# A change to a kernel

A Trainium2 kernel in raw Bass. Each change is traced through the code before it is run; then its result is given, and at the end why.

## The inputs

From the reference program:

~~~python
D_MODEL = 2048
BATCH = 1
SEQ = 128
DEPTH = 1
DEC_BATCH = 1
DEC_SEQ = 128
PAST_LEN = 128
GRID_W = 64
NORM_EPS = 1e-6
M_HEADS = 4
M_QK = 128
M_V = 256
M_CHUNK = 64
M_QK_W = M_HEADS * M_QK
M_V_W = M_HEADS * M_V
M_GATES = 4 * M_HEADS
A_HEADS = 16
A_KV = 4
A_GROUP = A_HEADS // A_KV
A_HD = 64
A_Q_W = A_HEADS * A_HD
A_KV_W = A_KV * A_HD
WINDOW = 128
ROPE_THETA = 10000.0
D_FF = 5632
N_MOD = 9
IN_SIZES = (M_QK_W, M_QK_W, M_V_W, M_V_W, M_GATES, A_Q_W, A_KV_W, A_KV_W, D_MODEL, D_MODEL)
IN_COLS = 2 * M_QK_W + 2 * M_V_W + M_GATES + A_Q_W + 2 * A_KV_W + 2 * D_MODEL
kernel_name = 'hybrid_mlstm_swa_flow_step'
~~~

The reference program's inputs, by name, type and shape:

~~~text
x_prompt: float32 [1, 128, 2048]
x_sample: float32 [1, 128, 2048]
cache_attn_k: float32 [1, 1, 128, 4, 64]
cache_attn_v: float32 [1, 1, 128, 4, 64]
state_mlstm_C: float32 [1, 1, 2, 4, 256, 128]
state_mlstm_n: float32 [1, 1, 2, 4, 128]
state_mlstm_m: float32 [1, 1, 2, 4]
c: float32 [1, 2048]
c_ctx: float32 [2048]
ada_w: float32 [1, 2048, 18432]
ada_b: float32 [1, 18432]
norm_ffn1_w: float32 [1, 2048]
ffn1_wi: float32 [1, 2048, 11264]
ffn1_wo: float32 [1, 5632, 2048]
norm_mix_w: float32 [1, 2048]
w_in: float32 [1, 2048, 8720]
mlstm_gate_b: float32 [1, 16]
mlstm_norm_w: float32 [1, 1024]
attn_q_norm_w: float32 [1, 64]
attn_k_norm_w: float32 [1, 64]
attn_sink: float32 [1, 16]
w_proj_m: float32 [1, 1024, 2048]
w_proj_a: float32 [1, 1024, 2048]
w_out: float32 [1, 2048, 2048]
norm_ffn2_w: float32 [1, 2048]
ffn2_wi: float32 [1, 2048, 11264]
ffn2_wo: float32 [1, 5632, 2048]
~~~

## The kernel

This version passes the check below. Parts that the changes do not touch are left out, as marked.

~~~python
from contextlib import ExitStack
import numpy as np
import concourse.bass as bass
from concourse import mybir
F32 = mybir.dt.float32
F32R = mybir.dt.float32r
ALU = mybir.AluOpType
ACT = mybir.ActivationFunctionType
AX = mybir.AxisListType
P = 128
D = 2048
KD = D // P
GROUPS = 2
CTX, LAT = 0, 1
TOK = GROUPS * P
CH = 512
NCH = D // CH
D_FF = 5632
FCH = D_FF // CH
MH, MQK, MV = 4, 128, 256
AH, AKV, HD = 16, 4, 64
NMOD = 9
EPS = 1e-6
GRID_W = 64
NEG = -3.0e38
IN_GATES = 2 * MH * MQK + 2 * MH * MV
VW = MV + 1
ZQ, ZK, ZV = 0, MH * MQK, 2 * MH * MQK
ZO = ZV + MH * VW
ZAQ = ZO + MH * MV
ZAK = ZAQ + AH * HD
ZAV = ZAK + AKV * HD
ZW = ZAV + AKV * HD
ZCH = (ZW - MH) // CH
NG = 4 * MH
IN_GM = ZCH * CH + NG
U_F1 = 0
FFN_UNITS = 16 + (FCH - 1) * 24 + 8
U_IN = U_F1 + FFN_UNITS
U_MERGE = U_IN + 8 * ZCH
U_OUT = U_MERGE + 24 * NCH
U_F2 = U_OUT + 8 * NCH
U_END = U_F2 + FFN_UNITS
AHEAD = 3
RAW, SPL = 4, 4
SH1, SC1, G1, SH2, SC2, G2, SH3, SC3, G3 = range(NMOD)
ADA_PRE = 8
C_ID, C_TRI, C_MASK, C_COS, C_SIN, C_SEL, C_TWO = 0, 128, 384, 640, 704, 768, 800
C_W = 816
# ... lines 50 to 71 left out
    def __init__(self, eng, sem):
        self.eng, self.sem, self.n = eng, sem, 0
    def __call__(self, *instructions):
        for ins in instructions:
            self.n += 1
            ins.then_inc(self.sem, 1)
        self.eng.wait_ge(self.sem, self.n)
def build(nc, I, O):
    ctx = ExitStack()
    with ctx:
        def sem(name):
            return ctx.enter_context(nc.semaphore(name))
        def sems(name, n):
            return [sem(f"{name}{i}") for i in range(n)]
        BASE = (nc.sbuf_base + 63) // 64 * 64
        top = [BASE]
        def place(name, shape, dt=F32, at=None):
            if at is not None:
                top[0] = at
            size = 4 * int(np.prod(shape[1:]))
            t = nc.alloc_sbuf_tensor_at(name, shape, dt, offset=top[0])
            top[0] += (size + 31) // 32 * 32
            assert top[0] <= 229344, (name, top[0])
            return t
        x = place("x", [P, GROUPS, D])
        xT_hi = place("xT_hi", [P, KD, TOK], F32R)
        xT_lo = place("xT_lo", [P, KD, TOK], F32R)
# ... lines 99 to 108 left out
        ROWS = top[0]
# ... lines 110 to 112 left out
        SLOT = top[0]
        acc = place("acc", [P, GROUPS, D])
        AFTER_ACC = top[0]
# ... lines 116 to 120 left out
        Z = place("Z", [P, GROUPS, ZW], at=SLOT)
        SCR = top[0]
        ada_w_sb = place("ada_w_sb", [P, 4, 4, CH])
        AFTER_ADA = top[0]
# ... lines 125 to 129 left out
        AFTER_ROWS = top[0]
        wg_raw = place("wg_raw", [P, KD, NG])
        wg = place("wg", [P, KD, 2, NG], F32R)
        AFTER_WG = top[0]
# ... lines 134 to 136 left out
        END = top[0]
        cache_k = place("cache_k", [P, AKV * HD])
        cache_v = place("cache_v", [P, AKV * HD])
        MN = top[0]
# ... lines 141 to 146 left out
        NC = 2 * GROUPS * MH
# ... lines 148 to 161 left out
        NM = top[0]
# ... lines 163 to 166 left out
        CT = place("CT", [P, 2 * MH, MV + 1], at=SCR + 16480)
# ... lines 168 to 182 left out
        sgm = place("sgm", [P, GROUPS, CH], at=SLOT)
# ... lines 184 to 186 left out
        ps = nc.alloc_psum_tensor("ps", [P, 8, CH], F32)
        gate_dram = nc.dram_tensor("gate_dram", (3, KD, GROUPS, P), F32).ap()
        ident = cst[:, C_ID:C_ID + P]
        raw_landed = sems("raw_landed", RAW)
        hi_ready, lo_ready, units_done = sem("hi_ready"), sem("lo_ready"), sem("units_done")
# ... lines 192 to 218 left out
        qk_ps, mb_ps, decays_ready, sT_ready, sv_ps, sv_copied, inter_ps, inter_added = (
            sem("qk_ps"), sem("mb_ps"), sem("decays_ready"), sem("sT_ready"), sem("sv_ps"), sem("sv_copied"),
            sem("inter_ps"), sem("inter_added"))
# ... lines 222 to 234 left out
        sgm_ready, sga_ready, gm_used, ga_used, mix_ready = (
            sem("sgm_ready"), sem("sga_ready"), sem("gm_used"), sem("ga_used"), sem("mix_ready"))
        mixT_ps, mixT_hi_ready, mixT_lo_ready = sem("mixT_ps"), sem("mixT_hi_ready"), sem("mixT_lo_ready")
        state_stored, kv_stored, sink_arg = sem("state_stored"), sem("kv_stored"), sem("sink_arg")
        def at_least(eng, s, v):
            if not isinstance(v, int) or v > 0:
                eng.wait_ge(s, v)
        blk = ctx.enter_context(nc.Block())
        @blk.sync
        def _(sp):
            sp.dma_start(cst[:], I["consts"]).then_inc(cst_landed, 16)
            for n, name in enumerate(("c_ctx", "c", "norm_ffn1_w", "norm_mix_w", "norm_ffn2_w")):
                src = I[name].rearrange("(k p) -> k p", p=P) if len(I[name].shape) == 1 else \
                    I[name].rearrange("a (k p) -> (a k) p", p=P)
                sp.dma_start(colrows[16 * n:16 * n + 16, :], src).then_inc(rows_landed, 16)
# ... lines 250 to 253 left out
            def tile(ts, tx, src):
                at_least(sp, lo_ready, 2 * (ts + tx) - 2 * RAW + 2)
                sp.dma_start(raw_w[:, ts % RAW, :, :], src).then_inc(raw_landed[ts % RAW], 16)
            def rows(w, q):
                return w[0].rearrange("(q k p) n -> q p k n", k=4, p=P)[q]
            def ffn(f, t0):
                wi, wo = I[f"ffn{f + 1}_wi"], I[f"ffn{f + 1}_wo"]
                def ffn_in(i, ts, tx):
                    for part in range(2):
                        for q in range(4):
                            tile(ts + 4 * part + q, tx, rows(wi, q)[:, :, bass.ds(i * CH + part * D_FF, CH)])
                def ffn_out(j, ts, tx):
                    src = wo[0].rearrange("(q k p) n -> p q k n", k=4, p=P)
                    for n in range(NCH):
                        s = src[:, bass.ds(j, 1), :, n * CH:(n + 1) * CH]
                        tile(ts + n, tx, s.rearrange("p a k n -> p (a k) n"))
# ... lines 270 to 283 left out
            with sp.Fori(0, NCH) as n:
                for q in range(4):
                    tile(U_MERGE // 2 + q, n * 12, rows(w_in, q)[:, :, bass.ds(n * CH + IN_GM, CH)])
                for q in range(4):
                    tile(U_MERGE // 2 + 4 + q, n * 12, rows(w_in, q)[:, :, bass.ds(n * CH + IN_GM + D, CH)])
                for q in range(2):
                    tile(U_MERGE // 2 + 8 + q, n * 12, rows(I["w_proj_m"], q)[:, :, bass.ds((n + n) * (CH // 2), CH)])
                for q in range(2):
                    tile(U_MERGE // 2 + 10 + q, n * 12, rows(I["w_proj_a"], q)[:, :, bass.ds((n + n) * (CH // 2), CH)])
            with sp.Fori(0, NCH) as n:
                for q in range(4):
# ... lines 295 to 304 left out
        def _(pool):
            pool.memset(acc[:], 0.0).then_inc(acc_done, 1)
            pool.wait_ge(ada_used, 4 * ADA_PRE + 4)
            def all_rows(ap, n):
                return ap.broadcast_to([P, n])
# ... lines 310 to 326 left out
            def gate_load(r):
                for g in range(GROUPS):
                    row = gate_dram[r].rearrange("(a k) g p -> g a k p", a=1)[g]
                    pool.dma_start(gate_bc[:, g, :].rearrange("q (k p) -> q k p", p=P),
                                   row.broadcast_to([P, KD, P])).then_inc(gate_landed, 16)
            def gate_store(r, at):
                pool.dma_start(gate_dram[r].rearrange("k g p -> (k g) p"), gate_rows[:, at, :]).then_inc(gate_stored, 16)
# ... lines 334 to 349 left out
            HN = AH + AKV
# ... lines 351 to 387 left out
            pool.memset(acc[:], 0.0).then_inc(acc_done, 1)
            pool.wait_ge(units_done, U_OUT)
            pool.wait_ge(gate_stored, 48)
            gate_load(1)
# ... lines 392 to 394 left out
        def _(pe):
            def ada_acc(c):
                at_least(pe, ada_rows_done, c)
                for q in range(4):
                    pe.wait_ge(ada_landed[q], 16 * (c + 1))
                    for j in range(4):
                        mm = pe.matmul(ps[32 * j:32 * j + 32, 6, :], ctile[:, 4 * q + j, :],
                                       ada_w_sb[:, q, j, :], start=(q == 0), stop=(q == 3))
                    mm.then_inc(ada_used, 1)
                    last = mm
            def ada_sel(c):
                pe.wait_ge(ada_rows_done, c + 1)
                at_least(pe, ada_cols_done, c)
                for b in range(4):
                    mm = pe.matmul(ps[32 * b:32 * b + 32, 7, 0:P], cst[:, C_SEL:C_SEL + 32],
                                   ada_rows_sb[:, b * P:(b + 1) * P], start=True, stop=True)
                mm.then_inc(ada_sel_done, 1)
            def ada_T(c):
                pe.wait_ge(ada_blk_ready, c + 1)
                pe.transpose(ps[:, 7, P:2 * P], ada_rows_sb[:, 0:P], ident).then_inc(ada_T_done, 1)
            def norm(s, banks=range(8)):
                pe.wait_ge(diag_ready, s + 1)
                for j in banks:
                    for b in range(2):
                        for g in range(GROUPS):
                            k = 2 * j + b
                            mm = pe.matmul(ps[:, j, b * TOK + g * P:b * TOK + (g + 1) * P],
                                           x[:, g, k * P:(k + 1) * P], diag[:, g, :], start=True, stop=True)
                    mm.then_inc(norm_ps, 1)
            def unit(us, ux, hi, lo, kb, banks, first, last):
                pe.wait_ge(lo_ready, us + ux + 1)
                slot = us % SPL
                for kk in range(2):
                    for g in range(GROUPS):
                        a_hi = hi[:, kb + kk, g * P:(g + 1) * P]
                        a_lo = lo[:, kb + kk, g * P:(g + 1) * P]
                        out = ps[:, banks + g, :]
                        pe.matmul(out, a_hi, w_hi[:, slot, kk, :], start=(first and kk == 0), stop=False)
                        pe.matmul(out, a_hi, w_lo[:, slot, kk, :], start=False, stop=False)
                        mm = pe.matmul(out, a_lo, w_hi[:, slot, kk, :], start=False, stop=(last and kk == 1))
                mm.then_inc(units_done, 1)
            def x_chunk(us, ux, banks, between=None, stage=None):
                for k in range(8):
                    if stage is not None:
                        pe.wait_ge(xT_lo_ready, 8 * stage + max(k + 1, 2))
                    unit(us + k, ux, xT_hi, xT_lo, 2 * k, banks, k == 0, k == 7)
                    if between:
                        between(k)
            def gate_T(vecs):
                for n, vec in enumerate(vecs):
                    mm = pe.transpose(ps[0:2 * KD, 7, n * P:(n + 1) * P],
                                      adacols[:, vec * KD:(vec + 1) * KD, :].rearrange("p k g -> p (k g)"), ident)
                mm.then_inc(gate_rows_ps, 1)
            def ffn(f, u0, stage):
                def ffn_in(i, us, ux, ada=None):
                    def g_between(k):
                        if ada is not None:
                            if k == 0:
                                ada_acc(ada)
                            if k == 2:
                                ada_sel(ada)
                            if k == 4:
                                ada_T(ada)
                            if k == 6:
                                pe.wait_ge(ada_cols_done, ada + 1)
                                gate_T((G1,))
                    def u_between(k):
                        if ada is not None:
                            if k == 4:
                                ada_acc(ada + 1)
                            if k == 6:
                                pe.wait_ge(gate_rows_ready, i)
                                ada_sel(ada + 1)
                            if k == 7:
                                ada_T(ada + 1)
                    first = isinstance(i, int)
                    if not first:
                        pe.wait_ge(silu_done, FCH * f + i)
                    x_chunk(us, ux, 0, g_between, stage if first else None)
                    if not first:
                        pe.wait_ge(h_done, FCH * f + i)
                        pe.wait_ge(acc_done, 45 * f + 4 * i - 3)
                    x_chunk(us + 8, ux, 2, u_between)
                def ffn_out(j, us, ux, epilogue=False):
                    for n in range(NCH):
                        banks = 4 if n % 2 == 0 else 2
                        if n == 0:
                            pe.wait_ge(hT_lo_ready, FCH * f + j + 1)
                        elif n == 1:
                            if epilogue:
                                pe.wait_ge(acc_done, 45 * f + 4 * j + 1)
                            else:
                                pe.wait_ge(h_done, FCH * f + j + 2)
                        else:
                            pe.wait_ge(acc_done, 45 * f + 4 * j + n)
                        for k in range(2):
                            unit(us + 2 * n + k, ux, hT_hi, hT_lo, 2 * k, banks, k == 0, k == 1)
                def h_transposes(i):
                    pe.wait_ge(h_done, FCH * f + i + 1)
                    if not isinstance(i, int):
                        pe.wait_ge(acc_done, 45 * f + 4 * i)
                    for b in range(4):
                        for g in range(GROUPS):
                            mm = pe.transpose(ps[:, 4 + b // 2, (b % 2) * TOK + g * P:(b % 2) * TOK + (g + 1) * P],
                                              h[:, g, b * P:(b + 1) * P], ident)
                    mm.then_inc(hT_ps, 1)
                ffn_in(0, u0, 0)
                h_transposes(0)
                with pe.Fori(1, FCH) as i:
                    ffn_in(i, u0 + 16, (i - 1) * 24, 2 * i + ADA_PRE - 2 if f == 0 else None)
                    ffn_out(i - 1, u0 + 32, (i - 1) * 24)
                    h_transposes(i)
# ... lines 507 to 521 left out
            def z_pair(c, ux):
                for m in range(2):
                    at_least(pe, z_copied, c + m - 1)
                    def between(k):
                        if k == 3:
                            ada_acc(c + m + 4 * G2 + 8)
                        if k == 5:
                            ada_sel(c + m + 4 * G2 + 8)
                        if k == 6:
                            ada_T(c + m + 4 * G2 + 8)
                    x_chunk(U_IN + 8 * m, ux, 2 * m, between, 1 if isinstance(c, int) and m == 0 else None)
            z_pair(0, 0)
            pe.wait_ge(wg_ready, 1)
            for k in range(KD):
                for half, xT in enumerate((xT_hi, xT_lo)):
                    mm = pe.matmul(ps[0:2 * NG, 4, 0:TOK], wg[:, k, :, :].rearrange("p a n -> p (a n)"), xT[:, k, :],
                                   start=(k + half == 0), stop=(k == KD - 1 and half == 1))
# ... lines 539 to 548 left out
            pe.wait_ge(z_copied, 7)
            x_chunk(U_IN + 64, 0, 0)
            pe.wait_ge(lf_ready, 1)
            for d in range(2):
# ... lines 553 to 588 left out
            def m_rows(i):
                d, g = i // 2, i % 2
                at_least(pe, decays_ready, i - 1)
                for hd in range(MH):
                    out = ps[:, 2 + i % 2, hd * P:(hd + 1) * P]
                    pe.matmul(out, ident, cst[:, C_MASK + d * P:C_MASK + (d + 1) * P], start=True, stop=False)
                    mm = pe.matmul(out, mcol[:, d, g * MH + hd:g * MH + hd + 1].to_broadcast([P, P]), ident,
                                   start=False, stop=True)
                mm.then_inc(mb_ps, 1)
            def sv(i):
                d, g = i // 2, i % 2
                pe.wait_ge(sT_ready, i + 1)
                for hd in range(MH):
                    n = 4 * i + hd
                    at_least(pe, sv_copied, n - 1)
                    pe.matmul(ps[:, 4 + n % 2, 0:VW], sT[:, i % 2, hd, :], Z[:, g, ZV + hd * VW:ZV + (hd + 1) * VW],
                              start=True, stop=True).then_inc(sv_ps, 1)
            pe.wait_ge(ones_ready, 1)
            for i in range(5):
                if i < 4:
                    m_rows(i)
                if i:
                    sv(i - 1)
            for n in range(2 * MH):
                d, hd = n // MH, n % MH
                at_least(pe, inter_added, n - 1)
                pe.matmul(ps[:, 6 + n % 2, 0:MV + 1], qkT[:, LAT, hd, :], CT[:, n, :], start=True, stop=True).then_inc(inter_ps, 1)
            pe.wait_ge(v_wk_ready, 2)
            pe.wait_ge(sv_copied, 16)
            for n in range(4):
                for j in range(4):
                    d, hd, a = n // 2, 2 * (n % 2) + j // 2, j % 2
                    mm = pe.matmul(ps[:, 2 + n, j * P:(j + 1) * P], v_wk[:, d, hd, a * P:(a + 1) * P],
                                   Z[:, CTX, ZK + hd * MQK:ZK + (hd + 1) * MQK], start=True, stop=True)
                mm.then_inc(state_ps, 1)
            for hd in range(MH):
                mm = pe.matmul(ps[0:2, 0, hd * P:(hd + 1) * P], wk[:, hd, :], Z[:, CTX, ZK + hd * MQK:ZK + (hd + 1) * MQK],
                               start=True, stop=True)
            mm.then_inc(state_ps, 1)
            pe.wait_ge(rope_done, 1)
            pe.wait_ge(state_copied, 3)
            pe.wait_ge(state_copied_act, 2)
            for n in range(4):
                g = n // 2
                for j in range(4):
                    o = ZAQ + (4 * (n % 2) + j) * P
                    mm = pe.transpose(ps[:, n, j * P:(j + 1) * P], Z[:, g, o:o + P], ident)
                mm.then_inc(atT_ps, 1)
            pe.wait_ge(k_dup_ready, 3)
            for n in range(3):
                pe.wait_ge(qT_copied, n + 1)
                for kv in range(AKV):
                    mm = pe.transpose(ps[:, n, kv * P:(kv + 1) * P], k_dup[:, n, kv, :, :].rearrange("p a d -> p (a d)"), ident)
                mm.then_inc(atT_ps, 1)
            def scores(i):
                at_least(pe, prob_ready, i - 1)
                if i < 4:
                    for j in range(2):
                        mm = pe.matmul(ps[:, i % 2, 256 * j:256 * (j + 1)], qT[:, CTX, 2 * i + j, :],
                                       kTz_ctx[:, i, :, :], start=True, stop=True)
                else:
                    mm = pe.matmul(ps[:, i % 2, :], qT[:, LAT, i - 4, :], kTz_lat[:, (i - 4) // 2, :, :],
                                   start=True, stop=True)
                mm.then_inc(score_ps, 1)
            def prob_transposes(i):
                pe.wait_ge(prob_ready, i + 1)
                at_least(pe, probT_ready, i - 1)
                for j in range(4):
                    mm = pe.transpose(ps[:, 2 + i % 2, j * P:(j + 1) * P], prob[:, i % 2, j * P:(j + 1) * P], ident)
                mm.then_inc(probT_ps, 1)
            def values(i):
                pe.wait_ge(probT_ready, i + 1)
                if i == 4:
                    pe.wait_ge(ha_ready, 1)
                for c in range(4 if i < 4 else 2):
                    hd = 4 * i + c if i < 4 else 2 * (i - 4) + c
                    out = ps[:, 4 + hd // 8, (hd % 8) * HD:(hd % 8 + 1) * HD]
                    v = ZAV + hd // 4 * HD
                    if i < 4:
                        mm = pe.matmul(out, probT[:, i % 2, c * P:(c + 1) * P], Z[:, CTX, v:v + HD], start=True, stop=True)
                    else:
                        o = 2 * c * P
                        pe.matmul(out, probT[:, i % 2, o:o + P], Z[:, LAT, v:v + HD], start=True, stop=False)
                        mm = pe.matmul(out, probT[:, i % 2, o + P:o + 2 * P], cache_v[:, v - ZAV:v - ZAV + HD],
                                       start=False, stop=True)
                mm.then_inc(pv_done, 1)
            pe.wait_ge(kT_copied, 3)
            pe.wait_ge(qT_copied, 4)
            for i in range(14):
                if i < 12:
                    scores(i)
                if 1 <= i <= 12:
                    prob_transposes(i - 1)
                if i >= 2:
                    values(i - 2)
            def blocks_T(at, done):
                for j in range(8):
                    for b in range(2):
                        for g in range(GROUPS):
                            mm = pe.transpose(ps[:, j, b * TOK + g * P:b * TOK + (g + 1) * P], at(g, 2 * j + b), ident)
                    mm.then_inc(done, 1)
            pe.wait_ge(ha_ready, 2)
            pe.wait_ge(hm_ready, 1)
            blocks_T(lambda g, k: Z[:, g, ZV + k * P + k // 2:ZV + (k + 1) * P + k // 2] if k < 8 else Z[:, g, ZAQ + (k - 8) * P:ZAQ + (k - 7) * P],
                     hcT_ps)
            pe.wait_ge(hcT_lo_ready, 8)
            def merge(n, ux):
                at_least(pe, sgm_ready, n)
                x_chunk(U_MERGE, ux, 0)
                at_least(pe, sga_ready, n)
                x_chunk(U_MERGE + 8, ux, 2)
                at_least(pe, gm_used, n)
                for k in range(4):
                    unit(U_MERGE + 16 + k, ux, hcT_hi, hcT_lo, 2 * k, 4, k == 0, k == 3)
                at_least(pe, mix_ready, n)
                for k in range(4):
                    unit(U_MERGE + 20 + k, ux, hcT_hi, hcT_lo, 8 + 2 * k, 6, k == 0, k == 3)
            merge(0, 0)
            with pe.Fori(1, NCH) as n:
                merge(n, n * 24)
            pe.wait_ge(mix_ready, NCH)
            blocks_T(lambda g, k: mix[:, g, k * P:(k + 1) * P], mixT_ps)
            for n in range(NCH):
                if n >= 2:
                    pe.wait_ge(x_updated, NCH + n - 1)
                for k in range(8):
                    if n == 0:
                        pe.wait_ge(mixT_lo_ready, min(k + 2, 8))
                    unit(U_OUT + 8 * n + k, 0, xT_hi, xT_lo, 2 * k, 2 * (n % 2), k == 0, k == 7)
            norm(2)
            ffn(1, U_F2, 2)
        @blk.scalar
        def _(act):
            chain = Chain(act, act_chain)
            def split(us, ux, n=1):
                if isinstance(ux, int) and us + ux >= U_END:
                    return
                slot = (us // 2) % RAW
                if us % 2 == 0:
                    act.wait_ge(raw_landed[slot], 16 * (us // 2 // RAW + 1) + ux * 2)
                at_least(act, units_done, us + ux - SPL + 1)
                half = us % 2
                act.copy(w_hi[:, us % SPL, :, :], raw_w[:, slot, 2 * half:2 * half + 2, :]).then_inc(hi_ready, 1)
            def ada_load(c, par, tiles=range(4)):
                src = I["ada_b"][0:1, bass.ds(c * CH, CH)].broadcast_to([GROUPS, CH])
                if 0 in tiles:
                    at_least(act, ada_rows_done, c - 1)
                    act.dma_start(ada_bias[0:GROUPS, par, :], src).then_inc(bias_landed[par], 16)
                for q in tiles:
                    w = I["ada_w"][0].rearrange("(q k p) n -> q p k n", k=4, p=P)[q]
                    at_least(act, ada_used, 4 * c + q - 3)
                    act.dma_start(ada_w_sb[:, q, :, :], w[:, :, bass.ds(c * CH, CH)]).then_inc(ada_landed[q], 16)
            def sumsq(s, n):
                at_least(act, x_updated, NCH * (s - 1) + n + 1)
                at_least(act, sumsq_ready, 2 * (NCH * s + n) if n else 0)
                for g in range(GROUPS):
                    act.activation(sg[:, g, :], x[:, g, n * CH:(n + 1) * CH], ACT.Square,
                                   accum_out=small[:, 4 * g + n:4 * g + n + 1]).then_inc(sumsq_ready, 1)
            def root(s):
                act.wait_ge(var_ready, s + 1)
                act.activation(small[:, 12:14], small[:, 10:12], ACT.Sqrt).then_inc(root_ready, 1)
            def norm(s, sh):
                act.wait_ge(acol_ready, s + 1)
                for j in range(8):
                    if j % 2:
# ... lines 754 to 761 left out
                        act.wait_ge(xm_act, 4 * s + j // 2 + 1)
                    else:
                        act.wait_ge(xm_ready, 4 * s + j // 2 + 1)
                    act.copy(xT_hi[:, 2 * j:2 * j + 2, :], xm[:, 2 * j:2 * j + 2, :]).then_inc(xT_hi_ready, 1)
            def ffn(f, u0):
                def hT_hi_of(i):
                    act.wait_ge(hT_ps, FCH * f + i + 1)
                    act.copy(hT_hi[:].rearrange("p (a b) t -> p a (b t)", a=2), ps[:, 4:6, :]).then_inc(hT_hi_ready, 1)
                def ffn_in(i, us, ux, ada=None, last=False):
                    first = isinstance(i, int) and i == 0
                    for k in range(16):
                        split(us + k + AHEAD, ux)
                        if k == 0 and not first:
                            hT_hi_of(i - 1)
                        if ada is not None and k == 2:
                            ada_load(ada + 1, 1)
                        if ada is not None and k == 14:
                            ada_load(ada + 2, 0, range(2) if last else range(4))
                        if k == 7:
                            act.wait_ge(units_done, us + ux + 8)
                            if not first:
                                act.wait_ge(h_done, FCH * f + i)
                            act.activation(sg[:], ps[:, 0:2, :], ACT.Silu).then_inc(silu_done, 1)
                def step(i, ux, last=False):
                    ffn_in(i, u0 + 16, ux, 2 * i + ADA_PRE - 2 if f == 0 else None, last)
                    for k in range(8):
                        split(u0 + 32 + k + AHEAD, ux)
                ffn_in(0, u0, 0)
                with act.Fori(1, FCH - 1) as i:
                    step(i, (i - 1) * 24)
                step(FCH - 1, (FCH - 2) * 24, True)
                for k in range(8):
                    split(u0 + 16 + 24 * (FCH - 1) + k + AHEAD, 0)
                    if k == 0:
                        hT_hi_of(FCH - 1)
# ... lines 797 to 811 left out
            for c in range(6, ADA_PRE):
                ada_load(c, c % 2)
            for u in range(AHEAD):
                split(u, 0)
            ada_load(ADA_PRE, 0)
            norm(0, SH1)
# ... lines 818 to 825 left out
            def z_pair(c, ux, last=False):
                for m in range(2):
                    for k in range(8):
                        split(U_IN + 8 * m + k + AHEAD, ux)
                        if k == 4 and not (last and m):
                            ada_load(c + m + 4 * G2 + 9, 1 - m)
                        if k == 7:
                            act.wait_ge(units_done, U_IN + 8 * m + 8 + ux)
                            src = ps[:, 2 * m:2 * m + 2, :]
                            if c == ZV // CH:
                                o = ZV + 2 * m * VW
                                dst = Z[:, :, o:o + 2 * VW].rearrange("p g (h v) -> p g h v", h=2)[:, :, :, 0:MV]
                                src = src.rearrange("p g (h v) -> p g h v", h=2)
                            else:
                                o = (c + m) * CH + (MH if c > ZV // CH else 0)
                                dst = Z[:, :, o:o + CH]
                            act.activation(dst, src, ACT.Sigmoid if c == 4 else ACT.Copy).then_inc(z_copied, 1)
            for c in range(0, 8, 2):
                z_pair(c, 8 * c, c == 6)
            for k in range(8):
                split(U_IN + 64 + k + AHEAD, 0)
            act.wait_ge(units_done, U_MERGE)
            act.copy(Z[:, :, ZW - CH:ZW], ps[:, 0:2, :]).then_inc(z_copied, 1)
            act.wait_ge(absf_ready, 1)
# ... lines 850 to 864 left out
            def decays_of(i):
                d, g = i // 2, i % 2
                act.wait_ge(mb_ps, i + 1)
                at_least(act, sT_ready, i - 1)
                for hd in range(MH):
                    ins = act.activation(decays[:, i % 2, hd, :], ps[:, 2 + i % 2, hd * P:(hd + 1) * P], ACT.Exp,
                                         bias=apad[:, d, g * MH + hd:g * MH + hd + 1], scale=-1.0)
                ins.then_inc(decays_ready, 1)
            def sv_copy(i):
                if i == 0:
                    act.wait_ge(CT_ps, 4)
                for hd in range(MH):
                    n = 4 * i + hd
                    act.wait_ge(sv_ps, n + 1)
                    act.copy(num[:, n, :], ps[:, 4 + n % 2, 0:MV + 1]).then_inc(sv_copied, 1)
            for i in range(5):
                if i < 4:
                    decays_of(i)
                if i:
                    sv_copy(i - 1)
            for n in range(2):
                act.wait_ge(state_ps, n + 1)
                act.wait_ge(inter_added, 8)
                act.copy(c_new[:, 0, 4 * n:4 * n + 4, :].rearrange("p a k -> p (a k)"), ps[:, 2 + n, :]).then_inc(state_copied_act, 1)
            act.wait_ge(den_ready, 1)
            for c in range(GROUPS * MH):
                act.activation(num[:, c, 0:MV], num[:, c, 0:MV], ACT.Copy, scale=den[:, c:c + 1]).then_inc(fw_ready, 1)
            for c in range(GROUPS * MH):
                g, o = c // MH, ZV + (c % MH) * VW
                act.wait_ge(h_summed, c + 1)
                act.activation(num[:, c, 0:MV], Z[:, g, o:o + MV], ACT.Square, accum_out=hstat[:, 0, c:c + 1]).then_inc(h_squared, 1)
            act.wait_ge(h_var, 1)
            act.activation(hstat[:, 2, :], hstat[:, 1, :], ACT.Sqrt).then_inc(h_root, 1)
            for n in range(4):
                act.wait_ge(atT_ps, n + 1)
                act.copy(qT[:, n // 2, 4 * (n % 2):4 * (n % 2) + 4, :].rearrange("p a t -> p (a t)"),
                         ps[:, n, :]).then_inc(qT_copied, 1)
            for i in range(12):
                act.wait_ge(neg_max_ready, i + 1)
                at_least(act, probT_ps, i - 1)
                heads, keys = (4, P) if i < 4 else (2, 2 * P)
                for c in range(heads):
                    col = 4 * i + c if i < 4 else AH + 2 * (i - 4) + c
                    ins = act.activation(prob[:, i % 2, c * keys:(c + 1) * keys], ps[:, i % 2, c * keys:(c + 1) * keys],
                                         ACT.Exp, bias=neg_max[:, col:col + 1], accum_out=row_sum[:, col:col + 1])
                ins.then_inc(prob_ready, 1)
                if i in (5, 11):
                    act.wait_ge(sink_arg, i // 6 + 1)
                    act.activation(stat[:, 1, 0:AH], stat[:, 0, 0:AH], ACT.Exp).then_inc(sink_exp, 1)
            def blocks_hi(hi, src_ps, done):
                for j in range(8):
                    act.wait_ge(src_ps, j + 1)
                    act.copy(hi[:, 2 * j:2 * j + 2, :].rearrange("p a t -> p (a t)"), ps[:, j, :]).then_inc(done, 1)
            blocks_hi(hcT_hi, hcT_ps, hcT_hi_ready)
            def merge(n, ux):
                for k in range(24):
                    split(U_MERGE + k + AHEAD, ux)
                    if k == 7:
                        act.wait_ge(units_done, U_MERGE + 8 + ux)
                        at_least(act, mix_ready, n)
                        act.activation(sgm[:], ps[:, 0:2, :], ACT.Sigmoid).then_inc(sgm_ready, 1)
                    if k == 15:
                        act.wait_ge(units_done, U_MERGE + 16 + ux)
                        act.activation(sga[:], ps[:, 2:4, :], ACT.Sigmoid).then_inc(sga_ready, 1)
            merge(0, 0)
            with act.Fori(1, NCH) as n:
                merge(n, n * 24)
            blocks_hi(xT_hi, mixT_ps, mixT_hi_ready)
            for k in range(8 * NCH):
                split(U_OUT + k + AHEAD, 0)
                if k % 8 == 4 and k > 8:
                    sumsq(2, k // 8 - 1)
            sumsq(2, 3)
            root(2)
            norm(2, SH3)
            ffn(1, U_F2)
        @blk.vector
        def _(dve):
            chain = Chain(dve, dve_chain)
            def split(us, ux):
                if isinstance(ux, int) and us + ux >= U_END:
                    return
                slot, half = (us // 2) % RAW, us % 2
                dve.wait_ge(hi_ready, us + ux + 1)
                dve.tensor_tensor(w_lo[:, us % SPL, :, :], raw_w[:, slot, 2 * half:2 * half + 2, :],
                                  w_hi[:, us % SPL, :, :].bitcast(F32), ALU.subtract).then_inc(lo_ready, 1)
            def ada_rows(c, par, uses):
                dve.wait_ge(ada_used, 4 * c + 4)
                dve.wait_ge(bias_landed[par], uses)
                at_least(dve, ada_T_done, c)
                dve.tensor_tensor(ada_rows_sb[:], ps[:, 6, :], ada_bias[:, par, :], ALU.add).then_inc(ada_rows_done, 1)
            def gates_copy(vecs, n):
                dve.wait_ge(gate_rows_ps, n)
                dve.tensor_copy(gate_rows[:, 0:len(vecs), :], ps[0:2 * KD, 7, 0:P * len(vecs)].rearrange("k (v p) -> k v p", p=P)
                                ).then_inc(gate_rows_ready, 1)
            def ada_blk(c):
                dve.wait_ge(ada_sel_done, c + 1)
                dve.tensor_copy(ada_rows_sb[:, 0:P], ps[:, 7, 0:P]).then_inc(ada_blk_ready, 1)
            def ada_cols(c):
                dve.wait_ge(ada_T_done, c + 1)
                dve.tensor_copy(adacols[:, bass.ds(4 * c, 4), :],
                                ps[:, 7, P:2 * P].rearrange("p (b x) -> p b x", x=32)[:, :, 0:GROUPS]).then_inc(ada_cols_done, 1)
            def scale(s, sc):
                dve.wait_ge(ada_cols_done, 4 * (sc + 1))
                dve.scalar_tensor_tensor(
                    acol[:], adacols[:, sc * KD:(sc + 1) * KD, :], 1.0,
                    normw[:, s, :].unsqueeze(2).to_broadcast([P, KD, GROUPS]), ALU.add, ALU.mult).then_inc(acol_ready, 1)
            def rms(s):
                dve.wait_ge(sumsq_ready, 2 * NCH * (s + 1))
                chain(dve.tensor_reduce(small[:, 8:10], small[:, 0:8].rearrange("p (g n) -> p g n", g=GROUPS), AX.X, ALU.add))
                dve.tensor_scalar(small[:, 10:12], small[:, 8:10], 1.0 / D, EPS, ALU.mult, ALU.add).then_inc(var_ready, 1)
                dve.wait_ge(root_ready, s + 1)
                chain(dve.reciprocal(small[:, 14:16], small[:, 12:14]))
                for g in range(GROUPS):
                    ins = dve.tensor_scalar(diag[:, g, :], ident, small[:, 14 + g:15 + g], None, ALU.mult)
                ins.then_inc(diag_ready, 1)
            def norm(s, sh):
                dve.wait_ge(acol_ready, s + 1)
                def modulate(j):
                    dve.wait_ge(norm_ps, 8 * s + j + 1)
                    for b in range(2):
                        for g in range(GROUPS):
                            k = 2 * j + b
                            ins = dve.tensor_scalar(xm[:, k, g * P:(g + 1) * P], ps[:, j, b * TOK + g * P:b * TOK + (g + 1) * P],
                                                    acol[:, k, g:g + 1], adacols[:, sh * KD + k, g:g + 1], ALU.mult, ALU.add)
                    ins.then_inc(xm_ready, 1)
                def low(j):
                    dve.wait_ge(xT_hi_ready, 8 * s + j + 1)
                    dve.tensor_tensor(xT_lo[:, 2 * j:2 * j + 2, :], xm[:, 2 * j:2 * j + 2, :],
                                      xT_hi[:, 2 * j:2 * j + 2, :].bitcast(F32), ALU.subtract).then_inc(xT_lo_ready, 1)
                modulate(0)
                for j in range(8):
                    if s == 0 and j < AHEAD:
                        split(j, 0)
                    if j % 2 == 0 and j < 6:
                        modulate(j + 2)
                    low(j)
            def ffn(f, u0):
                def hT_lo_of(i):
                    dve.wait_ge(hT_hi_ready, FCH * f + i + 1)
                    dve.tensor_tensor(hT_lo[:].rearrange("p (a b) t -> p a (b t)", a=2), ps[:, 4:6, :],
                                      hT_hi[:].bitcast(F32).rearrange("p (a b) t -> p a (b t)", a=2),
                                      ALU.subtract).then_inc(hT_lo_ready, 1)
                def ffn_in(i, us, ux, ada=None):
                    for k in range(16):
                        split(us + k + AHEAD, ux)
                        if k == 0 and not isinstance(i, int):
                            hT_lo_of(i - 1)
                        if ada is not None:
                            if k == 1:
                                ada_rows(ada, 0, 8 * ada + 16)
# ... lines 1016 to 1025 left out
                        if k == 15:
                            dve.wait_ge(units_done, us + ux + 16)
                            dve.wait_ge(silu_done, FCH * f + i + 1)
                            if not isinstance(i, int):
                                dve.wait_ge(hT_ps, FCH * f + i)
                            dve.tensor_tensor(h[:], sg[:], ps[:, 2:4, :], ALU.mult).then_inc(h_done, 1)
                            if ada is not None:
                                ada_cols(ada + 1)
                def ffn_out(j, us, ux, epilogue=False):
                    def add_acc(n):
                        c = slice(n * CH, (n + 1) * CH)
                        if n == 0:
                            dve.wait_ge(gate_landed, 32 * (2 * f + 1))
                            dve.wait_ge(acc_done, 45 * f + 4 * j + 1)
                        chain(dve.tensor_tensor(acc[:, :, c], acc[:, :, c], gate_bc[:, :, c], ALU.mult))
                        chain(dve.scalar_tensor_tensor(x[:, :, c], acc[:, :, c], 0.5, x[:, :, c], ALU.mult, ALU.add))
                    for k in range(8):
                        split(us + k + AHEAD, ux)
                        if k == 0 and epilogue:
                            hT_lo_of(j)
# ... lines 1046 to 1049 left out
                        if k % 2:
                            n = k // 2
                            c = slice(n * CH, (n + 1) * CH)
                            banks = 4 if n % 2 == 0 else 2
                            dve.wait_ge(units_done, us + ux + k + 1)
                            if not epilogue:
                                dve.wait_ge(acc_done, 45 * f + 4 * j + n + 1)
                                dve.tensor_tensor(acc[:, :, c], acc[:, :, c], ps[:, banks:banks + 2, :], ALU.add).then_inc(acc_done, 1)
                            else:
                                dve.tensor_tensor(acc[:, :, c], ps[:, banks:banks + 2, :], gate_bc[:, :, c], ALU.mult).then_inc(acc_done, 1)
                                dve.wait_ge(acc_done, 45 * f + 4 * j + n + 2)
                                dve.scalar_tensor_tensor(x[:, :, c], acc[:, :, c], 0.5, x[:, :, c], ALU.mult, ALU.add).then_inc(x_updated, 1)
                ffn_in(0, u0, 0)
                with dve.Fori(1, FCH) as i:
                    ffn_in(i, u0 + 16, (i - 1) * 24, 2 * i + ADA_PRE - 2 if f == 0 else None)
                    ffn_out(i - 1, u0 + 32, (i - 1) * 24)
                ffn_out(FCH - 1, u0 + 16 + 24 * (FCH - 1), 0, True)
# ... lines 1067 to 1093 left out
            def z_pair(c, ux):
                for m in range(2):
                    a = c + m + 4 * G2 + 8
                    for k in range(8):
                        split(U_IN + 8 * m + k + AHEAD, ux)
                        if k == 4:
                            ada_rows(a, m, 8 * c + 16 * (2 * G2 + 5))
                        if k == 6:
                            ada_blk(a)
                        if k == 7:
                            ada_cols(a)
# ... lines 1105 to 1113 left out
            def by_dgh(t):
                return t.rearrange("p d (g h) -> p d g h", g=GROUPS)
# ... lines 1116 to 1123 left out
            HN = AH + AKV
            Zqk = Z[:, :, ZAQ:ZAV]
            def head_squares(g, h0, n):
                z = Zqk[:, g, h0 * HD:(h0 + n) * HD].rearrange("p (h d) -> p h d", d=HD)
                chain(dve.tensor_tensor(head_tmp[:, 0:n, :], z, z, ALU.mult))
                chain(dve.tensor_reduce(stat[:, 0, HN * g + h0:HN * g + h0 + n], head_tmp[:, 0:n, :], AX.X, ALU.add))
            for k in range(8):
                split(U_IN + 64 + k + AHEAD, 0)
                if k in (2, 4):
                    dve.wait_ge(zo_ready, 1)
# ... lines 1134 to 1147 left out
            H = P // 2
# ... lines 1149 to 1177 left out
            for i in range(4):
                d, g = i // 2, i % 2
                dve.wait_ge(decays_ready, i + 1)
                dve.wait_ge(qk_ps, g + 1)
                at_least(dve, sv_ps, 4 * (i - 1))
                dve.scalar_tensor_tensor(sT[:, i % 2, :, :].rearrange("p h t -> p (h t)"), ps[:, g, :], MQK ** -0.5,
                                         decays[:, i % 2, :, :].rearrange("p h t -> p (h t)"),
                                         ALU.mult, ALU.mult).then_inc(sT_ready, 1)
            for n in range(2 * MH):
# ... lines 1187 to 1190 left out
                dve.scalar_tensor_tensor(num[:, col, :], ps[:, 6 + n % 2, 0:MV + 1], decay[:, d, hd:hd + 1],
                                         num[:, col, :], ALU.mult, ALU.add).then_inc(inter_added, 1)
            dve.wait_ge(wk_ready, 1)
            dve.wait_ge(sv_ps, 16)
# ... lines 1195 to 1197 left out
            den_col = num[:, :, MV:MV + 1].rearrange("p c a -> p (c a)")
            dve.wait_ge(inter_added, 8)
            dve.wait_ge(exps_ready, 1)
            chain(dve.scalar_tensor_tensor(den[:], den_col, -1.0, den_col, ALU.mult, ALU.max))
# ... lines 1202 to 1221 left out
                ins = dve.scalar_tensor_tensor(zh, zh, hstat[:, 3, c:c + 1], Z[:, g, ZO + o:ZO + o + MV], ALU.mult, ALU.mult)
            ins.then_inc(hm_ready, 1)
            dve.wait_ge(rope_done, 1)
            dve.wait_ge(hm_ready, 1)
            for n, src in enumerate((Z[:, CTX, ZAK:ZAV], Z[:, LAT, ZAK:ZAV], cache_k[:])):
                dve.tensor_copy(k_dup[:, n, :, :, :], src.rearrange("p (k d) -> p k d", d=HD).unsqueeze(2).to_broadcast([P, AKV, 2, HD])
                                ).then_inc(k_dup_ready, 1)
            dve.wait_ge(kT_zeroed, 2)
            for n, (dst, o) in enumerate(((kTz_ctx, 0), (kTz_lat, 0), (kTz_lat, P))):
                dve.wait_ge(atT_ps, 5 + n)
                for a in range(2):
                    r = slice(64 * a, 64 * a + 64)
                    ins = dve.tensor_copy(dst[r, :, a, o:o + P], ps[r, n, :].rearrange("p (k s) -> p k s", k=AKV))
                ins.then_inc(kT_copied, 1)
            def maxima(i):
                heads = 4 if i < 4 else 2
                col = 4 * i if i < 4 else AH + 2 * (i - 4)
                mx = neg_max[:, col:col + heads]
                dve.wait_ge(score_ps, i + 1)
                chain(dve.tensor_reduce(mx, ps[:, i % 2, :].rearrange("p (h s) -> p h s", h=heads), AX.X, ALU.max))
                chain(dve.tensor_tensor(mx, mx, sink[:, col % AH:col % AH + heads], ALU.max))
                dve.tensor_scalar(mx, mx, -1.0, None, ALU.mult).then_inc(neg_max_ready, 1)
            def probT_copy(i):
                dve.wait_ge(probT_ps, i + 1)
                at_least(dve, pv_done, i - 1)
                dve.tensor_copy(probT[:, i % 2, :], ps[:, 2 + i % 2, :]).then_inc(probT_ready, 1)
            def normalised(g):
                dve.tensor_tensor(Z[:, g, ZAQ:ZAK].rearrange("p (h d) -> p h d", d=HD),
                                  ps[:, 4:6, :].rearrange("p a (h d) -> p (a h) d", d=HD),
                                  stat[:, 2, 0:AH].unsqueeze(2).to_broadcast([P, AH, HD]), ALU.mult).then_inc(ha_ready, 1)
            def sums(g):
                s = slice(AH * g, AH * (g + 1))
                dve.tensor_tensor(stat[:, 0, 0:AH], sink[:], neg_max[:, s], ALU.add).then_inc(sink_arg, 1)
                dve.wait_ge(sink_exp, g + 1)
                chain(dve.tensor_tensor(stat[:, 2, 0:AH], stat[:, 1, 0:AH], row_sum[:, s], ALU.add))
                chain(dve.reciprocal(stat[:, 2, 0:AH], stat[:, 2, 0:AH]))
            for i in range(13):
                if i < 12:
                    maxima(i)
                if i:
                    probT_copy(i - 1)
                if i == 5:
                    dve.wait_ge(neg_max_ready, 4)
                    sums(CTX)
                    dve.wait_ge(pv_done, 4)
                    normalised(CTX)
            dve.wait_ge(ha_ready, 1)
            sums(LAT)
            dve.wait_ge(pv_done, 12)
            normalised(LAT)
            def blocks_lo(lo, hi, hi_done, done):
                for j in range(8):
                    dve.wait_ge(hi_done, j + 1)
                    dve.tensor_tensor(lo[:, 2 * j:2 * j + 2, :].rearrange("p a t -> p (a t)"), ps[:, j, :],
                                      hi[:, 2 * j:2 * j + 2, :].bitcast(F32).rearrange("p a t -> p (a t)"),
                                      ALU.subtract).then_inc(done, 1)
            blocks_lo(hcT_lo, hcT_hi, hcT_hi_ready, hcT_lo_ready)
            dve.wait_ge(kv_stored, 32)
            def merge(n, ux):
                for k in range(24):
                    split(U_MERGE + k + AHEAD, ux)
                    if k == 19:
                        dve.wait_ge(units_done, U_MERGE + 20 + ux)
                        dve.wait_ge(sgm_ready, n + 1)
                        dve.tensor_tensor(sgm[:], sgm[:], ps[:, 4:6, :], ALU.mult).then_inc(gm_used, 1)
                    if k == 23:
                        dve.wait_ge(units_done, U_MERGE + 24 + ux)
                        dve.wait_ge(sga_ready, n + 1)
                        dve.tensor_tensor(sga[:], sga[:], ps[:, 6:8, :], ALU.mult).then_inc(ga_used, 1)
                        dve.wait_ge(ga_used, n + 1)
                        dve.tensor_tensor(mix[:, :, bass.ds(n * CH, CH)], sgm[:], sga[:], ALU.add).then_inc(mix_ready, 1)
            merge(0, 0)
            with dve.Fori(1, NCH) as n:
                merge(n, n * 24)
            blocks_lo(xT_lo, xT_hi, mixT_hi_ready, mixT_lo_ready)
            for n in range(NCH):
                for k in range(8):
                    split(U_OUT + 8 * n + k + AHEAD, 0)
                c = slice(n * CH, (n + 1) * CH)
                dve.wait_ge(units_done, U_OUT + 8 * n + 8)
                dve.wait_ge(gate_landed, 64)
                chain(dve.tensor_tensor(y_tmp[:], ps[:, 2 * (n % 2):2 * (n % 2) + 2, :], gate_bc[:, :, c], ALU.mult))
                dve.tensor_tensor(x[:, :, c], x[:, :, c], y_tmp[:], ALU.add).then_inc(x_updated, 1)
            scale(2, SC3)
            rms(2)
            norm(2, SH3)
            ffn(1, U_F2)
INPUTS = ["x_prompt", "x_sample", "cache_attn_k", "cache_attn_v", "state_mlstm_C", "state_mlstm_n", "state_mlstm_m",
          "c", "c_ctx", "ada_w", "ada_b", "norm_ffn1_w", "ffn1_wi", "ffn1_wo", "norm_mix_w", "w_in", "mlstm_gate_b",
          "mlstm_norm_w", "attn_q_norm_w", "attn_k_norm_w", "attn_sink", "w_proj_m", "w_proj_a", "w_out",
          "norm_ffn2_w", "ffn2_wi", "ffn2_wo"]
OUTPUTS = [("y_prompt", (1, P, D)), ("y_sample", (1, P, D)), ("new_attn_k", (1, 1, P, AKV, HD)),
           ("new_attn_v", (1, 1, P, AKV, HD)), ("new_mlstm_C", (1, 1, 2, MH, MV, MQK)),
           ("new_mlstm_n", (1, 1, 2, MH, MQK)), ("new_mlstm_m", (1, 1, 2, MH))]
def kernel(**inputs):
    import concourse.bacc as bacc
    from concourse.bass_utils import run_bass_kernel_spmd
    nc = bacc.Bacc("TRN2", target_bir_lowering=False, num_devices=1)
    arrays, I, O = {}, {}, {}
    for name in INPUTS + ["consts"]:
        a = np.ascontiguousarray(shape_constants() if name == "consts" else inputs[name])
        arrays[f"in_{name}"] = a
        I[name] = nc.dram_tensor(f"in_{name}", a.shape, F32, kind="ExternalInput").ap()
    for name, shape in OUTPUTS:
        O[name] = nc.dram_tensor(f"out_{name}", shape, F32, kind="ExternalOutput").ap()
# ... lines 1327 to 1330 left out
~~~

## The check

Each version is built for the chip and then run in the instruction-level simulator with its race detector on. The run must end, and the outputs must be finite and agree with the reference within bounds. A version can fail by a data race, a semaphore race, a deadlock, NaN or inf, wrong values, a read of memory that it has not written, or a refusal by the build. The simulator fills memory that was never written with NaN and refuses most reads of bytes that still belong to an earlier tile. The race detector takes semaphore waits and drains, with what follows from them, as order. Queue order serves between TensorE's matmuls and transposes, except in the row-tile case below; on another engine it does not order a compute instruction's write after an earlier compute instruction's read, whatever the distance. It also counts as data races, when nothing orders them, two engines on one PSUM bank and 32-partition quadrant, reads included; two matmuls from different row tiles of one tiling mode into one bank and quadrant; and two Pool instructions in which different Q7 cores both read or both write the same 16 partitions, the cores being counted from each operand's start partition. A wait on an engine's compute instruction covers its earlier compute instructions. Most reads of SBUF or PSUM bytes last written under another tensor's name are refused, padding included.

## Change 1, to the kernel above

~~~diff
--- before.py
+++ after.py
@@ -634,6 +634,11 @@
                     o = ZAQ + (4 * (n % 2) + j) * P
                     mm = pe.transpose(ps[:, n, j * P:(j + 1) * P], Z[:, g, o:o + P], ident)
                 mm.then_inc(atT_ps, 1)
+            def gm_unit(k):
+                unit(U_MERGE + k, 0, xT_hi, xT_lo, 2 * k, 6, k == 0, k == 7)
+            pe.wait_ge(inter_added, 8)
+            for k in range(AHEAD):
+                gm_unit(k)
             pe.wait_ge(k_dup_ready, 3)
             for n in range(3):
                 pe.wait_ge(qT_copied, n + 1)
@@ -681,8 +686,12 @@
                     prob_transposes(i - 1)
                 if i >= 2:
                     values(i - 2)
+                if 1 <= i <= 8 - AHEAD:
+                    gm_unit(AHEAD + i - 1)
             def blocks_T(at, done):
                 for j in range(8):
+                    if j == 6:
+                        pe.wait_ge(sgm_ready, 1)
                     for b in range(2):
                         for g in range(GROUPS):
                             mm = pe.transpose(ps[:, j, b * TOK + g * P:b * TOK + (g + 1) * P], at(g, 2 * j + b), ident)
@@ -693,8 +702,9 @@
                      hcT_ps)
             pe.wait_ge(hcT_lo_ready, 8)
             def merge(n, ux):
-                at_least(pe, sgm_ready, n)
-                x_chunk(U_MERGE, ux, 0)
+                if not isinstance(n, int):
+                    pe.wait_ge(sgm_ready, n)
+                    x_chunk(U_MERGE, ux, 0)
                 at_least(pe, sga_ready, n)
                 x_chunk(U_MERGE + 8, ux, 2)
                 at_least(pe, gm_used, n)
@@ -911,13 +921,17 @@
                 if i in (5, 11):
                     act.wait_ge(sink_arg, i // 6 + 1)
                     act.activation(stat[:, 1, 0:AH], stat[:, 0, 0:AH], ACT.Exp).then_inc(sink_exp, 1)
+                if i < 8:
+                    split(U_MERGE + AHEAD + i, 0)
+            act.wait_ge(units_done, U_MERGE + 8)
+            act.activation(sgm[:], ps[:, 6:8, :], ACT.Sigmoid).then_inc(sgm_ready, 1)
             def blocks_hi(hi, src_ps, done):
                 for j in range(8):
                     act.wait_ge(src_ps, j + 1)
                     act.copy(hi[:, 2 * j:2 * j + 2, :].rearrange("p a t -> p (a t)"), ps[:, j, :]).then_inc(done, 1)
             blocks_hi(hcT_hi, hcT_ps, hcT_hi_ready)
             def merge(n, ux):
-                for k in range(24):
+                for k in range(8 if isinstance(n, int) else 0, 24):
                     split(U_MERGE + k + AHEAD, ux)
                     if k == 7:
                         act.wait_ge(units_done, U_MERGE + 8 + ux)
@@ -1258,6 +1272,8 @@
             for i in range(13):
                 if i < 12:
                     maxima(i)
+                if i < 8:
+                    split(U_MERGE + AHEAD + i, 0)
                 if i:
                     probT_copy(i - 1)
                 if i == 5:
@@ -1278,7 +1294,7 @@
             blocks_lo(hcT_lo, hcT_hi, hcT_hi_ready, hcT_lo_ready)
             dve.wait_ge(kv_stored, 32)
             def merge(n, ux):
-                for k in range(24):
+                for k in range(8 if isinstance(n, int) else 0, 24):
                     split(U_MERGE + k + AHEAD, ux)
                     if k == 19:
                         dve.wait_ge(units_done, U_MERGE + 20 + ux)
~~~

### Trace

1. The hunks in order.
- PE, after the q transposes: adds `gm_unit(k)`, which runs `unit(U_MERGE + k, ...)` into banks 6 and 7. It then waits `inter_added` 8 and runs units 0..2.
- PE, attention loop: `gm_unit(AHEAD + i - 1)` for i = 1..5, which is units 3..7. `blocks_T` gains a wait on `sgm_ready` 1 at j == 6.
- PE merge: the int call loses its `x_chunk(U_MERGE, ux, 0)` and its (empty) sgm wait.
- ACT, attention loop: `split(U_MERGE + AHEAD + i, 0)` for i < 8, last in the body. After the loop comes a wait on `units_done` U_MERGE + 8 and the Sigmoid of banks 6:8 into `sgm`.
- ACT merge: an int n starts at k = 8.
- DVE, attention loop: the same split for i < 8, between `maxima(i)` and `probT_copy(i - 1)`.
- DVE merge: an int n starts at k = 8.

2. Unit counts. ZV = 1024, ZO = 1024 + 4·257 = 2052, ZAQ = 3076, ZAK = 4100, ZAV = 4356, ZW = 4612. ZCH = 4608 / 512 = 9, so U_MERGE = U_IN + 72. The last split before attention, on ACT and on DVE, is `split(U_IN + 64 + k + AHEAD, 0)` with k = 7, which is U_IN + 74 = U_MERGE + 2. Hence `hi_ready` and `lo_ready` both stand at U_MERGE + 3 on entering the attention loop. The new splits cover U_MERGE + 3 .. U_MERGE + 10. The shortened merge(0) starts at k = 8 with U_MERGE + 11. The stream has no gap and no repeat.

3. Are banks 6 and 7 free at `gm_unit(0)`? The last printed users are `pe.matmul(ps[:, 6 + n % 2, 0:MV + 1], ...)` and DVE's addition that increments `inter_added`. The new `pe.wait_ge(inter_added, 8)` follows all eight reads. State matmuls use banks 2..5 and 0, scores 0 and 1, transposes 2 and 3, values 4 and 5. Each unit writes all 128 output rows from a 128-deep operand, so no smaller row tile is involved. The accumulation starts with `start` at k == 0 in each bank, and nothing else on PE enters bank 6 or 7 before k == 7. By the Trainium skill's PSUM page, a first matmul clears only its own bank's bits, so groups in other banks do not disturb this one. The printed lines close this.

4. May `sgm` be written early? It lies at SLOT, 2·512·4 = 4096 bytes, over Z[:, 0, 0:1024], which is CTX's ZQ and ZK. The last printed reads are the state matmuls with `Z[:, CTX, ZK + ...]`. They precede all gm units on PE, and ACT waits `units_done` U_MERGE + 8 before the write. Later reads of Z start at ZV = 1024 or above, so no read of renamed bytes appears. The bank 6 wait in `blocks_T` also orders the Sigmoid's read before the transposes overwrite banks 6 and 7.

5. Attention loop, first trip. DVE: `maxima(0)` waits `score_ps` 1 and gives `neg_max_ready` 1. Its split(U_MERGE + 3) then runs `dve.wait_ge(hi_ready, us + ux + 1)`, which is U_MERGE + 4. ACT at i = 0: `neg_max_ready` 1, the exps, `prob_ready` 1, then its split. That waits `units_done` U_MERGE + 3 - 4 + 1 = U_MERGE and takes `hi_ready` to U_MERGE + 4. DVE proceeds. PE i = 1: scores(1), transposes of prob 0, then gm_unit(3), needing `lo_ready` U_MERGE + 4. This is available.

6. Trips 1 to 4. At i = 2 PE's `values(0)` waits `probT_ready` 1. DVE gives it at i = 1 after its split, which needs ACT's i = 1 split, which needs `neg_max_ready` 2 from `maxima(1)`, already issued. At i = 4 ACT's split(U_MERGE + 7) waits `units_done` U_MERGE + 4, which is unit 3, run on PE at i = 1. ACT's `at_least(act, probT_ps, 3)` is met by PE's i = 3. After DVE's i = 4 split, `hi_ready` is U_MERGE + 8. No cycle so far.

7. Trip 5 contains the sink handshake. Does the split sit on the safe side of it on both engines? ACT's order at i = 5 is: exps with `prob_ready` 6, then
`act.wait_ge(sink_arg, i // 6 + 1)`, which is 1, then the Exp with `sink_exp`, then the added `split(U_MERGE + AHEAD + i, 0)`, which would take `hi_ready` from U_MERGE + 8 to U_MERGE + 9.
DVE's order at i = 5 is: `maxima(5)`, then the added `split(U_MERGE + AHEAD + i, 0)`, which waits `hi_ready` U_MERGE + 9, then `probT_copy(4)`, then under `if i == 5:` the call `sums(CTX)`, whose first instruction carries `.then_inc(sink_arg, 1)`.

8. Could `sink_arg` reach 1 some other way? Its only increment in the printed code is in `sums`, called first at i == 5 and then after the loop with LAT. ACT's only waits on it are for 1 and 2, matching those two calls. If hidden code raised it as well, the wait for 2 at i = 11 would no longer mean LAT's sum. Could `hi_ready` reach U_MERGE + 9 otherwise? Only ACT's split increments it, and step 2's count puts it at U_MERGE + 3 + 5 = U_MERGE + 8 after trips 0..4. The DVE wait is therefore one short.

9. The cycle: DVE is stopped at `hi_ready` U_MERGE + 9, whose increment is behind ACT's wait on `sink_arg` 1, whose increment is behind DVE's wait. Each engine's stream is in order, with waits included, so neither can pass. PE also stops: `values(4)` at i = 6 needs `probT_ready` 5, which DVE's `probT_copy(4)` would give after its split. Every schedule arrives here, since these waits do not depend on timing.

10. Remaining places. The trip with i = 11 has no split, so only i = 5 has this clash. In trip 7 ACT's split waits `units_done` U_MERGE + 7, unit 6 at PE's i = 4, and would be fine. Raw tiles: `tile` on sync waits `lo_ready` and only writes `raw_w`, so earlier splits merely release it earlier. The new split's `w_hi` slot is guarded by `units_done`, and `w_lo` through `hi_ready`. In merge(0), skipping k = 7 on ACT removes its `sgm` write, replaced by the earlier one, so `sgm_ready` would count 1 before the loop at n = 1 as DVE's `sgm_ready, n + 1` wants.

11. Weighing: no earlier race is visible in banks 6 and 7, in the `sgm` bytes or in the weight slots. The certain fault is the wait cycle between ACT and DVE in attention trip 5. The forecast is that the run stops with those two engines waiting on each other.

Verdict before the run: it deadlocks (chance of passing: 2 in 100).

### Result

The version deadlocked.

~~~text
DeadlockException: Deadlock detected!
simulate(): machine quiescent with 8 timeline(s) still parked — deadlock:
  Core 0: DVE waits for ACT, ACT waits for DVE.
  The program has branches, so an instruction said to be still to come may never run.
  Core 0: DVE is stuck at I-7602 (TensorTensor, kernel.py:963): hi_ready (Sem104) is 344 and must be >= 345. ACT I-6083 (TensorCopy, kernel.py:741) would add 1, but comes 2 instructions after I-6080, where ACT is stuck; 143 more instructions would add to it.
  Core 0: ACT is stuck at I-6080 (Activation, kernel.py:923): sink_arg (Sem234) is 0 and must be >= 1. DVE I-7607 (TensorTensor, kernel.py:1268) would add 1, but comes 3 instructions after I-7602, where DVE is stuck; 1 more instruction would add to it.
  Core 0: PE is stuck at I-3161 (EventSemaphore, just before kernel.py:676): probT_ready (Sem217) is 4 and must be >= 5. DVE I-7605 (TensorCopy, kernel.py:1261) would add 1, but comes 2 instructions after I-7602, where DVE is stuck; 7 more instructions would add to it.
  Core 0: PL is stuck at I-925 (Memset, kernel.py:388): mix_ready (Sem228) is 0 and must be >= 4. DVE I-7741 (TensorTensor, kernel.py:1308) would add 1, but comes 76 instructions after I-7602, where DVE is stuck; 1 more instruction would add to it.
  Core 0: SP is stuck at I-8304 (FusedRegOps, just before kernel.py:256): lo_ready (Sem105) is 344 and must be >= 346. DVE I-7602 (TensorTensor, kernel.py:963) would add 1, but DVE is stuck at it; 119 more instructions would ad
~~~

## Trying a fix

Steps 7 to 9 found this fault: `hi_ready` 344 is U_MERGE + 8, the missing 345 is ACT's trip-5 split, and `sink_arg` 0 is DVE's later `sums(CTX)`. ACT's added split must precede its `sink_arg` wait, matching DVE's order.

~~~diff
--- before.py
+++ after.py
@@ -919,9 +919,9 @@
                                          ACT.Exp, bias=neg_max[:, col:col + 1], accum_out=row_sum[:, col:col + 1])
                 ins.then_inc(prob_ready, 1)
+                if i < 8:
+                    split(U_MERGE + AHEAD + i, 0)
                 if i in (5, 11):
                     act.wait_ge(sink_arg, i // 6 + 1)
                     act.activation(stat[:, 1, 0:AH], stat[:, 0, 0:AH], ACT.Exp).then_inc(sink_exp, 1)
-                if i < 8:
-                    split(U_MERGE + AHEAD + i, 0)
             act.wait_ge(units_done, U_MERGE + 8)
             act.activation(sgm[:], ps[:, 6:8, :], ACT.Sigmoid).then_inc(sgm_ready, 1)
~~~

In trip 5 ACT's split needs `units_done` U_MERGE + 5, and unit 4 runs at PE's i = 2, so `hi_ready` reaches 345 before ACT waits for `sink_arg`. DVE then reaches `sums(CTX)`. No count, address or bank use changes. The remaining risk is a fault the stop hid, chiefly the early `sgm` write over Z or a left-out user of banks 6 and 7; the printed waits cover the printed users. Chance of passing: 87 in 100.

The patched version passed the check.

The run confirms that moving ACT's split ends the wait cycle and that no second fault showed in the check; the patched version was not run on a chip. The patch cures the fault and adds no wait: it only swaps two pieces of ACT's order, so in trip 5 the sink Exp now follows the split. Nothing of the change is given up. By the printed lines, moving DVE's split behind its `if i == 5:` block is another place for the repair, untried.

## Why change 1 failed

The deciding rule comes from the code: each engine's stream meets its waits in order, so two engines stop for good when each waits for an increment that stands behind the other's wait.

Before the change these splits stood in `merge(0, 0)`, after the attention loop on both engines, so the sink handshake had no split between its ends.

A chip would hang too (not run): the semaphores would wait the same way, and the Trainium skill's page on debugging hangs names an unsatisfiable set of semaphore waits as a cause of hangs.

The trace in hindsight. Steps 7 to 9 decided it, and they hold. Step 8 rested on the printed lines for sole increments; the message's count of one more `sink_arg` increment after the pending one supports it. Steps 3 and 4, on banks 6 and 7 and the `sgm` bytes, leaned on printed users only, with lines left out. The patched version keeps both and passes, which settles them for the checker, not for the chip.

To carry over. When paired work that hands over by a semaphore is inserted into loops on two engines which already exchange another semaphore in some trips, compare its place against that exchange on both engines in those trips. Here the producer's half had to precede its `sink_arg` wait, because the consumer's half precedes the `sink_arg` increment.
